# A change to a kernel

A Trainium2 kernel in raw Bass. Each change is traced through the code before it is run; then its result is given, and at the end why.

## The inputs

From the reference program:

~~~python
D_MODEL = 1024
BATCH = 1
SEQ = 256
DEPTH = 2
GRID_W = 64
CTX_LEN = 256
ATT_HEADS = 8
ATT_KV_HEADS = 2
ATT_HEAD_DIM = 64
ATT_GROUP = ATT_HEADS // ATT_KV_HEADS
WINDOW = 128
ATT_BLOCK = 128
ATT_SPAN = ATT_BLOCK + 2 * WINDOW
ROPE_THETA = 10000.0
ML_HEADS = 4
ML_QK_DIM = 64
ML_V_DIM = 128
ML_CHUNK = 64
ML_CONV = 5
GATE_CAP = 15.0
ATT_WIDTH = ATT_HEADS * ATT_HEAD_DIM
ATT_KV_WIDTH = ATT_KV_HEADS * ATT_HEAD_DIM
ML_QK_WIDTH = ML_HEADS * ML_QK_DIM
ML_WIDTH = ML_HEADS * ML_V_DIM
ML_GATES = 4 * ML_HEADS
MIX_WIDTH = ATT_WIDTH + ML_WIDTH
SPLIT_SIZES = (ATT_WIDTH, ATT_KV_WIDTH, ATT_KV_WIDTH, ML_QK_WIDTH, ML_QK_WIDTH, ML_WIDTH, ML_WIDTH, ML_GATES)
IN_WIDTH = ATT_WIDTH + 2 * ATT_KV_WIDTH + 2 * ML_QK_WIDTH + 2 * ML_WIDTH + ML_GATES
FFN_DIM = 2816
N_EXPERTS = 8
TOP_K = 2
EPS = 1e-6
HEAD_DIM = 64
N_MIX_HEADS = D_MODEL // HEAD_DIM
CONV_WIDTH = D_MODEL // 4
CONV_GROUPS = CONV_WIDTH // HEAD_DIM
RET_HEADS = (N_MIX_HEADS - CONV_GROUPS) // 2
def setup_inputs(seed=0):
    out = dict(first_inputs(seed))
    for name, value in second_inputs(seed + 1).items():
        if name != "x":
            out[name + "_2"] = value
    return out
def setup_inputs(seed=0):
    import zlib
    import numpy as np
    out = dict(_drawn_inputs(seed))
    spreads = {}
    factors = {'norm1_g': 3.488,
     'norm2_g': 3.143,
     'conv_b': 7.092,
     'attn_sink': 8.0,
     'g_att': 5.706,
     'g_ml': 7.583,
     'b_router': 8.0,
     'rel_bias_2': 5.198}
    for name, (base, spread) in spreads.items():
        noise = np.random.default_rng([zlib.crc32(name.encode()), seed]).standard_normal(out[name].shape)
        drawn = base * np.exp(spread * noise) if base else spread * noise
        out[name] = jnp.asarray(drawn.astype(out[name].dtype))
    for name, factor in factors.items():
        out[name] = (out[name] * factor).astype(out[name].dtype)
    return out
~~~

## The kernel

This version passes the check below. Parts that the changes do not touch are left out, as marked.

~~~python
import math
import numpy as np
import concourse.bass as bass
from concourse import mybir
from contextlib import ExitStack
F32 = mybir.dt.float32
F32R = mybir.dt.float32r
BF16 = mybir.dt.bfloat16
ALU = mybir.AluOpType
ACT = mybir.ActivationFunctionType
AX = mybir.AxisListType
RING = 4
SLOT = 2048
UNITS = 3
UNIT = 1024
FF = 2816
# ... lines 17 to 23 stand in the diff
def param_layout():
# ... lines 25 to 31 left out
    at, out = 0, {}
# ... lines 33 to 42 left out
    at, out = 0, {}
# ... lines 44 to 47 left out
def constants():
# ... lines 49 to 122 left out
    B[:, :128] = np.eye(128)
# ... lines 124 to 132 stand in the diff
            self.value[k] = self.n
        for t in free:
            self.value["free", t] = self.n
        return self.sem, 1
# ... lines 137 to 139 left out
    def at(self, *key):
        if self.known:
            return self.sem, self.value[key]
        return self.sem, 0
# ... lines 144 to 148 left out
    def wait_ge(self, sem, value):
        if self.seen.get(id(sem), 0) < value:
            self.seen[id(sem)] = value
            self.e.wait_ge(sem, value)
# ... lines 153 to 166 left out
def schedule():
# ... lines 168 to 170 left out
        for _ in range(min(n, len(todo))):
# ... lines 172 to 174 left out
    def tok(*name, key, idx, cols):
        out.append(("tok", name, [((name, k), key, idx, [(128 * k, c0, w) for c0, w in cols]) for k in range(8)]))
    def split(*name, key, idx, c0, nk=8):
        groups = [range(k0, min(k0 + 8, nk)) for k0 in range(0, nk, 8)]
        out.append(("split", name, [((name, k0), key, idx, [(128 * k, c0, 128) for k in ks])
                                    for k0, ks in zip(range(0, nk, 8), groups)]))
    def duo(a, b, key, idx, ca, cb):
        out.append(("duo", (a, b), [((n, 0), key, idx, [(128 * k, c, 128) for k in range(8)]) for n, c in ((a, ca), (b, cb))]))
# ... lines 183 to 203 left out
    for l in range(2):
        out.append(("mix", l))
        i_att, rest = [0], list(REST)
        def more():
            if rest:
                out.append(("rest", l, rest.pop(0)))
        def beside(what, j):
            for _ in range(BESIDE[l][what][j]):
                out.append(("att", l, i_att[0]))
                i_att[0] += 1
                more()
        def project(*name, pumped=0, **more):
            gemm(*name, key="w_in", idx=(l,), **more)
            if l == 0:
                pump(pumped)
            out.append(("evict", name))
        if l == 0:
            for j in range(4):
                project("cp", l, j, c0=768 + 128 * j, pumped=(2, 1, 1, 1)[j])
# ... lines 223 to 247 stand in the diff
                out.append(("vm", l, part, tb))
                if (part, tb) == (0, 0):
                    for _ in range(6):
                        more()
                beside("vm", 4 * part + tb)
        for m in range(4):
# ... lines 254 to 260 stand in the diff
        while rest:
            more()
# ... lines 263 to 318 left out
        key, ix = "w_in_2", (l,)
# ... lines 320 to 391 left out
REST = ["g0", "g1", "g2", "g3", "lf_exp", "lf_ln", "lf_neg", "on",
# ... lines 393 to 398 left out
    for st in steps:
# ... lines 400 to 403 left out
class Stream:
    def __init__(self, steps):
        self.at, self.plan, self.held, self.n = {}, [], [], 0
# ... lines 407 to 416 stand in the diff
            if st[0] == "pump":
                pieces = [(st, "w_mod.T", (st[1],), [(128 * st[2], 0, 1024)])]
            elif isinstance(st[-1], list):
                pieces = st[-1]
            else:
                continue
            for name, key, idx, parts in pieces:
                w = sum(p[2] for p in parts)
                if used + w > SLOT:
# ... lines 426 to 431 stand in the diff
                    self.unit[name] = len(self.units)
                    self.units.append(name)
                    self.stage_of.append(stage)
                    self.last.append(stretch)
                for r, c, w_ in parts:
# ... lines 437 to 443 stand in the diff
    W = Stream(steps)
    with ctx:
        def sb(name, cols, dt=F32):
            return ctx.enter_context(nc.sbuf_tensor(name, [128, cols], dt))
        def sem(name):
            return ctx.enter_context(nc.semaphore(name))
        sums = Signal(sem("sums_done"))
        vec = Signal(sem("vector_done"))
        act = Signal(sem("scalar_done"))
        pool = Signal(sem("pool_done"))
        hi_ready = Signal(sem("weights_high"))
        lo_ready = Signal(sem("weights_low"))
        s_ring = [sem(f"ring_loaded{i}") for i in range(RING)]
# ... lines 457 to 463 left out
        b_in = nc.dram_tensor("in_b", [128, 384], F32, kind="ExternalInput").ap()
# ... lines 465 to 470 stand in the diff
        with nc.sbuf_tensor("YSl", [128, 2048], F32R) as YSlt:
            pass
        CD = sb("constd", 2048)
        CB = sb("constb", 384, BF16)
        with nc.sbuf_tensor("XTr", [128, 8 * 512], F32R) as XTr:
            pass
        XT = sb("XT", 8 * 512)
        with nc.sbuf_tensor("HTr", [128, 8 * 512], F32R) as HTr:
            pass
        HT = sb("HT", 8 * 512)
# ... lines 481 to 487 left out
        def share(*tensors):
            with ExitStack() as part:
                return [part.enter_context(nc.sbuf_tensor(n_, [128, w_], d_)) for n_, w_, d_ in tensors]
        CROW, JUNK, arena = share(("CROW", 2048, F32), ("JUNK", 2048, BF16), ("arena", 24432, F32))
        _, _, G0, AS0, HH0, GSH0, GSL0, _, UH0, UL0 = share(
# ... lines 493 to 498 stand in the diff
            ("GTx", 1024, F32), ("PKx", 512, F32R), ("SCx", 512, F32R))
        UH2, UL2, XHt, XLt, arena2 = share(("UH2", UNITS * UNIT, F32R), ("UL2", UNITS * UNIT, F32R),
                                           ("XH", 2048, F32R), ("XL", 2048, F32R), ("arena2", 17700, F32))
        keep = [("k0", UNITS * UNIT, F32R), ("k1", UNITS * UNIT, F32R), ("k2", 2048, F32R), ("k3", 2048, F32R)]
        _, _, _, _, Gh2, Gl2, CV = share(*keep, ("Gh2", NF * 256, F32R), ("Gl2", NF * 256, F32R), ("CV", 2624, F32))
        banks = [ctx.enter_context(nc.psum_tensor(f"bank{i}", [128, 512], F32)) for i in range(8)]
        players, _ = param_layout()
        clay, _ = const_layout()
# ... lines 507 to 528 left out
        H = view(HT, 0, 8, 512)
# ... lines 530 to 544 left out
        V_A = view(arena, 4096, 4, 128)
# ... lines 546 to 548 left out
        V_M = view(arena, 9728, 4, 4, 129)
# ... lines 550 to 580 left out
        GK = view(small, 160, 4, 16)
        G = view(G0, 0, NF, 512)
        AS = view(AS0, 0, 2, 512)
# ... lines 584 to 589 stand in the diff
        HTh = view(HTK, 0, 2, 1024)
# ... lines 591 to 604 left out
        XH, XL = view(XHt, 0, 8, 256), view(XLt, 0, 8, 256)
# ... lines 606 to 632 left out
        def largest_expert(e):
# ... lines 634 to 649 stand in the diff
            return [(2 * hp + r, c, qb) for c in range(l, 2) for hp in range(4) for qb in range(2) for r in range(2)]
# ... lines 651 to 664 left out
                if ("free", prior[tile]) in signal.value:
                    w.wait_ge(*signal.at("free", prior[tile]))
            return banks[bank[tile]]
        def take(w, tile):
            assign(tile)
            return cleared(w, tile)
        def give(*tiles):
            for t in tiles:
                order.append(bank[t])
        def psum(tile):
            return banks[bank.get(tile, 0)]
# ... lines 676 to 690 left out
        def tensor_program(e):
            w = Lane(e)
            def mm(out, lhsT, rhs, start, stop):
                return e.matmul(out, lhsT, rhs, start=start, stop=stop, skip_group_check=True)
            def idle(b, n):
                for _ in range(n):
                    mm(b[:, 0:384], IB, CB[:, 0:384], True, True)
            def side_by_side(st, dsts, starts, hi, lo, ready):
                us = [unit(p[0]) for p in st[2]]
                for u, _, _ in us:
                    w.wait_ge(*lo_ready.at(u))
                for k in range(8):
                    w.wait_ge(*ready(k))
                    c = slice(128 * k, 128 * k + 128)
                    for n_, (u, wh, wl) in enumerate(us):
                        mm(dsts[n_], wh[:, c], hi(k), k == 0 and starts[n_], False)
                        mm(dsts[n_], wh[:, c], lo(k), False, False)
# ... lines 708 to 729 stand in the diff
                b = take(w, tile)
# ... lines 731 to 751 left out
            def project(st, rhs, n):
                tile, pieces = st[1], st[2]
                b = psum(tile) if pieces[0][0][1] else take(w, tile)
                for p in pieces:
                    k = p[0][1]
                    w.wait_ge(*loaded(p[0]))
                    w.wait_ge(*act.at("n1", tile[1], k))
                    i = mm(b[:, 0:n], wap(p[0]), rhs(k), k == 0, k == 7)
                if k == 7:
                    i.then_inc(*sums.up(tile))
                    give(tile)
            def by_token(st, tiles, lhs, width):
                for tb, tile in enumerate(tiles):
                    b = take(w, tile)
                    for k, p in enumerate(st[2]):
                        w.wait_ge(*loaded(p[0]))
# ... lines 768 to 773 stand in the diff
                for n_, p in enumerate(pieces):
                    u, wh, wl = unit(p[0])
                    w.wait_ge(*lo_ready.at(u))
# ... lines 777 to 785 left out
                    i.then_inc(*sums.up(("unit", u), *([tile] if n_ == len(pieces) - 1 else [])))
# ... lines 787 to 838 left out
            def beside(l, name):
                if name[0] == "g":
                    gi = int(name[1])
                    tile = ("g", l, gi)
                    b = take(w, tile)
                    w.wait_ge(s_load[3], 16)
                    w.wait_ge(*act.at("gate", l))
                    mm(b[0:4, :], con("sel", 4 * gi, 4, 16), GR[0:16, :], True, True).then_inc(*sums.up(tile))
                    give(tile)
                elif name == "emt_mm":
                    b = take(w, ("emt", l))
                    w.wait_ge(*act.at("em", l))
                    for t in range(2 * l, 4):
                        for d in range(2):
                            c0 = 8 * t + 4 * d
                            op = mm(b[:, c0:c0 + 4], BC[0:4, d, 128 * t:128 * t + 128], con("I", 0, 4, 4), True, True)
                    op.then_inc(*sums.up(("emt", l)))
                    give(("emt", l))
                elif name == "uc_mm":
                    b = take(w, ("uc", l))
                    w.wait_ge(*vec.at("u", l))
                    for d in range(2):
                        for s in range(4):
                            c0 = 16 * d + 4 * s
                            op = mm(b[:, c0:c0 + 4], LF[0:4, d, 128 * s:128 * s + 128], con("I", 0, 4, 4), True, True)
                    op.then_inc(*sums.up(("uc", l)))
                    give(("uc", l))
                elif name == "ends_mm":
                    b = take(w, ("ends", l))
                    w.wait_ge(*vec.at("ends", l))
                    mm(b[:, 0:32], con("one", 0, 128, 4), view(arena, 15888, 32)[0:4, :], True,
                       True).then_inc(*sums.up(("ends", l)))
                    give(("ends", l))
            def join_part(l, m, ks):
                t0 = 256 * l
                tile = ("wo", l, m)
                for k in ks:
                    p = (tile, k)
                    w.wait_ge(*loaded(p))
# ... lines 878 to 881 left out
                    i = mm(psum(tile)[:, 0:512 - t0], wap(p), AT[:, k, t0:512] if k < 4 else H[:, k, t0:512], k == 0, k == 7)
# ... lines 883 to 903 stand in the diff
                w_ = slice(128 * m, 128 * m + 128)
# ... lines 905 to 917 left out
            def memory(l):
# ... lines 919 to 951 left out
                def states(p, d):
# ... lines 953 to 958 stand in the diff
                        if j == 0 or j > l:
                            take(w, tile)
                        w.wait_ge(*vec.at("ks", l, d, j))
# ... lines 962 to 1246 left out
            for st in steps:
# ... lines 1248 to 1276 left out
                elif kind == "turned":
                    b = psum(("turned",)) if l else take(w, ("turned",))
                    w.wait_ge(s_load[1], 16)
                    w.wait_ge(*act.at("rows", l))
# ... lines 1281 to 1284 left out
                        give(("turned",))
# ... lines 1286 to 1293 stand in the diff
                    if what in ("q", "om"):
# ... lines 1295 to 1341 left out
                elif kind == "duo":
                    what = st[1][0][0]
                    if what == "f1":
                        bs = [take(w, n_) for n_ in st[1]]
                        idle(bs[0], 18)
# ... lines 1347 to 1363 stand in the diff
                    for k in last[:2]:
                        w.wait_ge(*vec.at("cl", l, k))
                    out_block(l, range(4), last[:2])
                    w.wait_ge(*vec.at("cl", l, last[2]))
# ... lines 1368 to 1373 left out
                    tile = ("vm", l, part, tb)
# ... lines 1375 to 1398 left out
                    memory(l)
# ... lines 1400 to 1408 stand in the diff
                    elif what == "u1":
# ... lines 1410 to 1519 left out
        def scalar_program(e):
# ... lines 1521 to 1523 left out
            def copy(out, in_):
                return e.copy(out, in_)
            def apply(out, in_, func, bias=0.0, scale=1.0):
                return e.activation(out, in_, func, bias=bias, scale=scale)
            def split_high(now, ahead=UNITS + 1):
                stage = W.stage_of[now]
# ... lines 1530 to 1535 stand in the diff
                    done_hi[0] += 1
# ... lines 1537 to 1549 left out
                    apply(SQ[:, 1 + (k - 1) % 3 if k else 0, 0:n], src(k), ACT.Square).then_inc(*act.up(("square", tile, k)))
# ... lines 1551 to 1557 stand in the diff
                        if u >= t0:
                            apply(H[:, k, u:v], H[:, k, u:v], ACT.Identity, bias=MD(l)[:, 8 * shift + k, c:c + 1],
# ... lines 1560 to 1566 stand in the diff
            def attend(l, i):
                tiles = tiles1(l)
# ... lines 1569 to 1634 left out
                              scale=DEN[:, g, t:t + 1]).then_inc(*act.up(("first", l, h), free=[tile]))
# ... lines 1636 to 1658 left out
                    tile = ("st", l, p, d, l)
# ... lines 1660 to 1793 left out
            for st in steps:
# ... lines 1795 to 1819 left out
                elif kind == "mix":
# ... lines 1821 to 1829 stand in the diff
                    t0 = 256 * l
# ... lines 1831 to 1852 left out
                elif kind == "swap":
# ... lines 1854 to 1856 left out
                    copy(KZ[64:128, 1, :], b[64:128, :]).then_inc(*act.up(("kz", l, 1)))
                    copy(KZ[0:64, 2, :], b[0:64, :]).then_inc(*act.up(("kz", l, 2), free=[("swap", l)]))
                elif kind == "tok":
                    l = st[1][1]
                    for tb in range(4):
# ... lines 1862 to 1867 stand in the diff
                        evict(st, V_M[:, tb, 2 * part:2 * part + 2, 0:128], psum(st)[:, 0:256].rearrange("p (h c) -> p h c", h=2))
# ... lines 1869 to 1872 left out
                elif kind == "gate_out":
                    t0 = 256 * l
                    for m in range(4):
                        w.wait_ge(*act.at("om", l, m))
                        apply(OM[:, m, t0:512], OM[:, m, t0:512], ACT.Sigmoid).then_inc(*act.up(("sig", l, m)))
                elif kind == "memory":
                    memory(l)
                elif kind == "ffn":
# ... lines 1881 to 1883 left out
# ... lines 1884 to 1892 stand in the diff
# ... lines 1893 to 2019 left out
        def vector_program(e):
# ... lines 2021 to 2024 left out
            def tt(out, a, b, op):
                return e.tensor_tensor(out, a, b, op)
# ... lines 2027 to 2032 left out
# ... lines 2033 to 2038 stand in the diff
# ... lines 2039 to 2044 left out
            def normalised(what, l, t0, ks=range(8)):
                n = 512 - t0
                wide = ("wide", ("stat", l, {"n1": "n1g", "n2": "n2g"}[what]))
                w.wait_ge(*sums.at(*wide))
                for k in ks:
                    tt(H[:, k, t0:512], X[:, k, t0:512], psum(wide)[:, 0:n], ALU.mult).then_inc(
                        *vec.up((what + "m", l, k), free=[wide]))
# ... lines 2052 to 2077 left out
            def evict(tile, out, in_, key=None):
                w.wait_ge(*sums.at(*tile))
                e.tensor_copy(out, in_).then_inc(*vec.up(key or tile, free=[tile]))
# ... lines 2081 to 2261 left out
                               ALU.mult).then_inc(*vec.up(("ks", l, d, j), free=[tile]))
# ... lines 2263 to 2272 left out
                        tile = ("st", l, p, d, j)
# ... lines 2274 to 2386 left out
                e.tensor_copy(TW[:, :, :, 1:2], con("tok").unsqueeze(2).unsqueeze(3).to_broadcast([128, 2, 8, 1])).then_inc(
                    *vec.up(("tw",)))
# ... lines 2389 to 2546 left out
            for st in steps:
# ... lines 2548 to 2557 left out
                elif kind == "first_sums":
                    tile = ("stat", 0, "n1g")
                    for k in range(1, 8):
# ... lines 2561 to 2563 left out
                        tt(H[:, 0, :], H[:, 0, :], H[:, k, :], ALU.add).then_inc(*vec.up(("added", tile, k)))
                elif kind == "turned" and l:
# ... lines 2566 to 2569 left out
                    gain(0, "n1g", 1)
# ... lines 2571 to 2578 stand in the diff
                        w.wait_ge(s_load[3], 16)
# ... lines 2580 to 2613 left out
                elif kind == "ffn":
# ... lines 2615 to 2619 left out
                    for k in range(10):
                        if k < 8:
                            tt(H[:, k, :], X[:, k, :], psum(wide)[:, :], ALU.mult).then_inc(*vec.up(("n2m", 0, k), free=[wide]))
                        if k >= 2:
                            w.wait_ge(*act.at("hh", k - 2))
# ... lines 2625 to 2632 stand in the diff
                        product2(st[1][1], 0)
                    elif st[1][0] == "u3":
                        low2(st[1][1], st[1][2] - 1)
                elif kind == "ffn_gate":
                    m = l
                    w.wait_ge(*act.at("silu", m))
                    w.wait_ge(*sums.at("f3", m))
                    tt(G[:, m, :], AS[:, m % 2, :], psum(("f3", m))[:, :], ALU.mult).then_inc(*vec.up(("g", m), free=[("f3", m)]))
# ... lines 2641 to 2786 left out
                        tile = ("wo2", l, p)
# ... lines 2788 to 2792 left out
                            *vec.up(("wo2", l, 2 * p), ("wo2", l, 2 * p + 1), free=[tile]))
# ... lines 2794 to 2810 left out
        def gpsimd_program(e):
# ... lines 2812 to 2841 left out
            for st in single(steps):
# ... lines 2843 to 2857 left out
                elif kind == "mix":
                    if l == 1:
                        running_sum(("stat", 1, "n1g"), 512, SQN)
                        w.wait_ge(*sums.at("stat", 1, "n1g"))
                    clear(arena[:, 11792:13872], "clear", l, 2)
# ... lines 2863 to 2868 stand in the diff
                    clear(arena[:, 14864:15888], "mxz", l)
                    w.wait_ge(*vec.at("u", l))
                    clear(arena[:, 11792:12816], "since", l)
                elif kind == "ffn_gate" and 5 <= l < 11:
# ... lines 2873 to 2879 left out
                elif kind == "block2":
                    if l:
                        w.wait_ge(*sums.at("d2", 0, 7))
                    else:
                        for engine in (sums, vec, act):
                            w.wait_ge(*engine.at("bar", "second"))
# ... lines 2886 to 2888 left out
                elif kind == "up2":
                    w.wait_ge(*vec.at("xl", l, "mid", 7))
                    clear(CV[:, 0:516], "pad", l)
        def sync_program(e):
# ... lines 2893 to 2911 stand in the diff
        signals = (sums, vec, act, pool, hi_ready, lo_ready)
# ... lines 2913 to 2976 left out
    for key, idx, r0, c0, w, n, off in plan:
# ... lines 2978 to 2987 left out
~~~

## The check

Each version is built for the chip and then run in the instruction-level simulator with its race detector on. The run must end, and the outputs must be finite and agree with the reference within bounds. A version can fail by a data race, a semaphore race, a deadlock, NaN or inf, wrong values, a read of memory that it has not written, or a refusal by the build. The simulator fills memory that was never written with NaN and refuses most reads of bytes that still belong to an earlier tile.

## Change 1, to the kernel above

~~~diff
--- before.py
+++ after.py
@@ -17,7 +17,7 @@
 NF = FF // 128
 NEG = -1.0e30
 BESIDE = ({"vm": (0, 2, 2, 2, 3, 3, 3, 3), "om": (2, 3, 2, 3, 2, 2, 2, 3)},
-          {"vm": (0, 1, 1, 1, 1, 2, 2, 2), "om": (1, 2, 1, 2, 1, 1, 1, 2)})
+          {"vm": (1, 3, 3, 3), "om": (1, 2, 1, 2, 1, 2, 1, 2)})
 EPS = 1e-6
 LN_EPS = 1e-5
 ALPHA = (2.0 * 2) ** 0.25
@@ -124,9 +124,11 @@
     B[:, 128:256] = np.where(p[None] > p[:, None], NEG, 0)
     B[:, 256:384] = np.where(p[None] < p[:, None], NEG, 0)
     return C, B
+ALLS=[]
 class Signal:
     def __init__(self, sem):
         self.sem, self.n, self.value, self.known = sem, 0, {}, False
+        ALLS.append(self)
     def up(self, *keys, free=()):
         self.n += 1
         for k in keys:
@@ -223,25 +225,48 @@
                 if j:
                     out.append(("rest", l, f"conv{j - 1}"))
         else:
-            out.append(("conv_in", l, [((("cp", l, j), k), "w_in", (l,), [(128 * k, 768 + 128 * j, 128)])
-                                       for j in range(4) for k in range(8)]))
-            for j in range(4):
+            duo(("cp", l, 2), ("cp", l, 3), "w_in", (l,), 1024, 1152)
+            out.append(("evict", ("cp", l, 2)))
+            out.append(("evict", ("cp", l, 3)))
+            for j in range(2):
+                split("cp", l, j, key="w_in", idx=(l,), c0=768 + 128 * j)
                 out.append(("evict", ("cp", l, j)))
         for m in range(4):
-            project("q", l, m, c0=128 * m, pumped=(1, 2, 2, 2)[m])
+            if l:
+                split("q", l, m, key="w_in", idx=(l,), c0=128 * m)
+                out.append(("evict", ("q", l, m)))
+            else:
+                project("q", l, m, c0=128 * m, pumped=(1, 2, 2, 2)[m])
             for name in ((("conv3",), ("convs",), (), ()), (("conv0", "conv1"), ("conv2", "conv3"), ("convs",), ()))[l][m]:
                 out.append(("rest", l, name))
-        project("kf", l, c0=512, pumped=2)
+        if l:
+            split("kf", l, key="w_in", idx=(l,), c0=512)
+            out.append(("evict", ("kf", l)))
+        else:
+            project("kf", l, c0=512, pumped=2)
         for m in range(5):
             out.append(("rope", l, m))
-        tok("va", l, key="w_in", idx=(l,), cols=((640, 128), (2304, 16)))
         if l == 0:
+            tok("va", l, key="w_in", idx=(l,), cols=((640, 128), (2304, 16)))
             pump(2)
+        else:
+            for ks in ((0, 1, 2), (3, 4, 5), (6, 7)):
+                name = ("vg", l, 0, ks[0])
+                out.append(("rows1", l, 0, ks, [(name, "w_in", (l,), [(128 * k, c, n) for k in ks
+                                                                      for c, n in ((640, 128), (2304, 16), (1280, 128))])]))
         out.append(("gates", l))
         out.append(("evict", ("gate", l)))
         out.append(("swap", l))
         out.append(("rest", l, "mxz"))
-        for part in range(2):
+        for j in range(4 * l):
+            ks = (2 * j, 2 * j + 1)
+            name = ("vg", l, 1, ks[0])
+            out.append(("rows1", l, 1, ks, [(name, "w_in", (l,), [(128 * k, 1408, 384) for k in ks])]))
+            if j == 0:
+                for _ in range(6):
+                    more()
+            beside("vm", j)
+        for part in range(2 - 2 * l):
             out.append(("tokw", ("vm", l, part), [((("vm", l, part), k), "w_in", (l,), [(128 * k, 1280 + 256 * part, 256)])
                                                   for k in range(8)]))
             for tb in range(4):
@@ -254,7 +279,11 @@
             name = ("om", l, m)
             pieces = [((name, k), "w_in", (l,), [(128 * k, 1792 + 128 * m, 128)]) for k in range(8)]
             for half in range(2):
-                out.append(("gemm", name, pieces[4 * half:4 * half + 4]))
+                if l:
+                    out.append(("split", name, [((name, 4 * half), "w_in", (l,), [(128 * k, 1792 + 128 * m, 128)
+                                                                                 for k in range(4 * half, 4 * half + 4)])]))
+                else:
+                    out.append(("gemm", name, pieces[4 * half:4 * half + 4]))
                 if half:
                     out.append(("evict", name))
                 beside("om", 2 * m + half)
@@ -407,10 +436,14 @@
         self.unit, self.units, self.stage_of, self.first, self.last = {}, [], [], {}, []
         used = SLOT
         stage, stretch = None, 0
+        self.place, self.turn, self.earlier = [], [], []
         for st in single(steps):
-            if st[0] in ("ffn", "route", "second", "ahead"):
+            if st[0] in ("ffn", "route", "second", "ahead") or st == ("mix", 1):
                 stretch += 1
                 self.first[st] = len(self.units)
+            if st == ("mix", 1):
+                stage = "mixed"
+                self.first[stage] = len(self.units)
             if st[0] in ("ffn", "route", "second"):
                 stage = st[0]
                 self.first[stage] = len(self.units)
@@ -426,6 +459,11 @@
                     used = 0
                     self.n += 1
                     self.held.append([])
+                    place = self.place[-1] + 1 if self.place else 0
+                    place = 0 if place >= (RING - 1 if stage == "mixed" else RING) else place
+                    self.earlier.append(max((n for n, p in enumerate(self.place) if p == place), default=None))
+                    self.turn.append(self.place.count(place))
+                    self.place.append(place)
                 self.at[name] = (self.n - 1, used, w)
                 self.held[-1].append((st[0], name))
                 if st[0] in SPLITS:
@@ -437,7 +475,7 @@
                     self.plan.append((key, idx, r, c, w_, self.n - 1, used))
                     used += w_
         self.last = [len(self.last) - self.last[::-1].index(s) for s in self.last]
-SPLITS = ("split", "duo", "rows2", "wo2", "f2", "up", "down")
+SPLITS = ("split", "duo", "rows1", "rows2", "wo2", "f2", "up", "down")
 def build(nc, np_cols, nc_cols):
     ctx = ExitStack()
     steps = schedule()
@@ -465,6 +503,8 @@
         w_in = nc.dram_tensor("in_w", [W.n, 128, SLOT], F32, kind="ExternalInput").ap()
         out_d = nc.dram_tensor("out_y", [128, 8 * 256], F32, kind="ExternalOutput").ap()
         scratch = nc.dram_tensor("bias_scratch", [6, 128, 384], F32, kind="Internal").ap()
+        with nc.sbuf_tensor("ring_rounded", [128, RING * SLOT], F32R) as ring_:
+            pass
         ring = sb("ring", RING * SLOT)
         PR = sb("params", np_cols)
         CS = sb("consts", nc_cols - 2048)
@@ -493,6 +533,7 @@
             ("CROW0", 2048, F32), ("JUNK0", 2048, BF16), ("G0", NF * 512, F32), ("AS0", 1024, F32), ("HH0", 4096, F32R),
             ("GSH0", 1024, F32R), ("GSL0", 1024, F32R), ("gap0", 368, F32), ("UH0", UNITS * UNIT, F32R),
             ("UL0", UNITS * UNIT, F32R))
+        HHC, _, HHG = share(("HHC", 3072, F32R), ("under", 17168, F32), ("HHG", 1024, F32R))
         UH1, UL1, HGh, HGl, GhE, GlE, HTK, ASx, GTx, PKx, SCx = share(
             ("UH1", UNITS * UNIT, F32R), ("UL1", UNITS * UNIT, F32R), ("HGh", 2048, F32R), ("HGl", 2048, F32R),
             ("Gh", NF * 256, F32R), ("Gl", NF * 256, F32R), ("HTK", 2048, F32R), ("ASx", 1024, F32),
@@ -584,6 +625,7 @@
         GSH, GSL = view(GSH0, 0, 2, 512), view(GSL0, 0, 2, 512)
         HH, HL = view(HH0, 0, 8, 512), view(HTr, 0, 8, 512)
         rb = view(BIAS, 768, 128)
+        HHM = [HHC[:, 512 * k:512 * k + 512] for k in range(6)] + [HHG[:, 512 * k:512 * k + 512] for k in range(2)]
         def staged(k):
             return (HH[:, 0, :], HH[:, 1, :]) if k == NF - 1 else (GSH[:, k % 2, :], GSL[:, k % 2, :])
         toe = bass.AP(scratch.tensor, 127, [[383, 128], [128 * 384, 6], [1, 256]])
@@ -634,16 +676,39 @@
             return e.value_load(CNT[0:1, 0:1], min_val=0, max_val=256)
         def wap(piece, c=0, w=None):
             n, off, full = W.at[piece]
-            o = (n % RING) * SLOT + off + c
+            o = W.place[n] * SLOT + off + c
             return ring[:, o:o + (full if w is None else w)]
         def loaded(piece):
             n = W.at[piece][0]
-            return s_ring[n % RING], 16 * (n // RING + 1)
+            return s_ring[W.place[n]], 16 * (W.turn[n] + 1)
+        def released(w, n):
+            for kind, name in W.held[n]:
+                if kind in SPLITS and W.stage_of[W.unit[name]] == "mixed":
+                    w.wait_ge(*sums.at("unit", W.unit[name]))
+                elif kind in SPLITS:
+                    w.wait_ge(*lo_ready.at(W.unit[name]))
+                elif kind == "pump":
+                    w.wait_ge(*vec.at(*name))
+                elif kind == "rows":
+                    w.wait_ge(*sums.at("rows", name[1], name[2] // 4))
+                elif kind == "gemm":
+                    w.wait_ge(*sums.at(*name[0]))
+                else:
+                    w.wait_ge(*sums.at(*name[0], 3))
+        def by_pool(u):
+            name = W.units[u]
+            return W.stage_of[u] == "mixed" and (name[0] == "vg" and name[2] == 1 or name[0][0] == "om")
+        def low_at(u):
+            return pool.at("low", u) if by_pool(u) else lo_ready.at(u)
         def unit(piece):
             u = W.unit[piece]
             stage = W.stage_of[u]
             i = (u - W.first[stage]) % UNITS
             w = W.at[piece][2]
+            if stage == "mixed":
+                n, off, _ = W.at[piece]
+                o = W.place[n] * SLOT + off
+                return u, (YSlt[:, 512:512 + w], ring_[:, 3 * SLOT:3 * SLOT + w], ring_[:, 3 * SLOT + UNIT:3 * SLOT + UNIT + w])[i], ring_[:, o:o + w]
             hi_, lo_ = UNIT_MEM[stage]
             return u, hi_[:, UNIT * i:UNIT * i + w], lo_[:, UNIT * i:UNIT * i + w]
         def tiles1(l):
@@ -708,22 +773,22 @@
                         i = mm(dsts[n_], wl[:, c], hi(k), False, k == 7)
                         if k == 7:
                             i.then_inc(*sums.up(("unit", u), st[1][n_]))
-            def low_parts_later(st, dsts, starts, l, what):
+            def low_parts_later(st, dsts, starts, high, low, high_at, low_part_at):
                 us = [unit(p[0]) for p in st[2]]
                 for u, _, _ in us:
                     w.wait_ge(*lo_ready.at(u))
                 for k in range(10):
                     if k < 8:
-                        w.wait_ge(*act.at("xh", l, what, k))
+                        w.wait_ge(*high_at(k))
                         c = slice(128 * k, 128 * k + 128)
                         for n_, (u, wh, wl) in enumerate(us):
-                            mm(dsts[n_], wh[:, c], XH[:, k, :], k == 0 and starts[n_], False)
-                            mm(dsts[n_], wl[:, c], XH[:, k, :], False, False)
+                            mm(dsts[n_], wh[:, c], high(k), k == 0 and starts[n_], False)
+                            mm(dsts[n_], wl[:, c], high(k), False, False)
                     if k >= 2:
-                        w.wait_ge(*vec.at("xl", l, what, k - 2))
+                        w.wait_ge(*low_part_at(k - 2))
                         c = slice(128 * (k - 2), 128 * (k - 2) + 128)
                         for n_, (u, wh, wl) in enumerate(us):
-                            i = mm(dsts[n_], wh[:, c], XL[:, k - 2, :], False, k == 9)
+                            i = mm(dsts[n_], wh[:, c], low(k - 2), False, k == 9)
                             if k == 9:
                                 i.then_inc(*sums.up(("unit", u), st[1][n_]))
             def moments(tile, nblk, nt, src):
@@ -768,6 +833,43 @@
                         i = mm(b[:, 0:width], lhs(k, tb), wap(p[0]), k == 0, k == 7)
                     i.then_inc(*sums.up(tile))
                     give(tile)
+            def mixed(st, t0):
+                tile, (piece, _, _, parts) = st[1], st[2][0]
+                k0 = piece[1]
+                b = psum(tile) if k0 else take(w, tile)
+                u, wh, wl = unit(piece)
+                w.wait_ge(*low_at(u))
+                for j in range(len(parts)):
+                    k = k0 + j
+                    c = slice(128 * j, 128 * j + 128)
+                    w.wait_ge(*vec.at("lm", k))
+                    mm(b[:, 0:512 - t0], wh[:, c], HHM[k][:, t0:512], k == 0, False)
+                    mm(b[:, 0:512 - t0], wh[:, c], HL[:, k, t0:512], False, False)
+                    i = mm(b[:, 0:512 - t0], wl[:, c], HHM[k][:, t0:512], False, k == 7)
+                i.then_inc(*sums.up(("unit", u), *([tile] if k == 7 else [])))
+                if k == 7:
+                    give(tile)
+            def values_by_token(st):
+                _, l, part, ks, pieces = st
+                n = (272, 384)[part]
+                tiles = [("vg", l, part, tb) for tb in range(4)]
+                if ks[0] == 0:
+                    for tile in tiles:
+                        take(w, tile)
+                u, wh, wl = unit(pieces[0][0])
+                w.wait_ge(*low_at(u))
+                for j, k in enumerate(ks):
+                    c = slice(n * j, n * j + n)
+                    w.wait_ge(*vec.at("lm", k))
+                    for tb in range(4):
+                        t = slice(128 * tb, 128 * tb + 128)
+                        dst = psum(tiles[tb])[:, 0:n]
+                        mm(dst, HHM[k][:, t], wh[:, c], k == 0, False)
+                        mm(dst, HHM[k][:, t], wl[:, c], False, False)
+                        i = mm(dst, HL[:, k, t], wh[:, c], False, k == 7)
+                i.then_inc(*sums.up(("unit", u), *(tiles if k == 7 else [])))
+                if k == 7:
+                    give(*tiles)
             def by_halves(st, tile, dst, hi, lo, ready):
                 pieces = st[2]
                 done = 0
@@ -883,21 +985,6 @@
                 if ks[-1] == 7:
                     i.then_inc(*sums.up(tile))
                     give(tile)
-            def conv_in(l):
-                t0 = 256 * l
-                tiles = [("cp", l, j) for j in range(4)]
-                bs = [take(w, tile) for tile in tiles]
-                idle(bs[0], 12)
-                for k in range(8):
-                    w.wait_ge(*act.at("n1", l, k))
-                    for j in range(4):
-                        u = t0 if j < 2 else 0
-                        p = (tiles[j], k)
-                        w.wait_ge(*loaded(p))
-                        i = mm(bs[j][:, 0:512 - u], wap(p), H[:, k, u:512], k == 0, k == 7)
-                        if k == 7:
-                            i.then_inc(*sums.up(tiles[j]))
-                give(*tiles)
             def down_part(k, m):
                 _, wh, wl = unit(("f2", k))
                 gh, gl = staged(k)
@@ -953,6 +1040,8 @@
                     w.wait_ge(*pool.at("ones", l))
                     w.wait_ge(*act.at("vm", l, 1, 2))
                     w.wait_ge(*vec.at("vm", l, 1, 3))
+                    if l:
+                        w.wait_ge(*vec.at("vm", l, 0, 3))
                     for j in range(3):
                         s = ORDER[d][j]
                         tile = ("st", l, p, d, max(j, l))
@@ -1286,8 +1375,6 @@
                 elif kind == "mix" and l == 1:
                     last_moments(("stat", 1, "n1g"), 4, SQN, 8)
                     spread_root(("stat", 1, "n1g"), 4, 4)
-                elif kind == "conv_in":
-                    conv_in(l)
                 elif kind == "gemm":
                     what, l = st[1][0], st[1][1]
                     t0 = 256 * l
@@ -1347,17 +1434,25 @@
                         side_by_side(st, [b[:, :] for b in bs], (True, True), lambda k: HH[:, k, :], lambda k: HL[:, k, :],
                                      lambda k: vec.at("hl", k))
                         give(*st[1])
+                    elif what == "cp":
+                        bs = [take(w, n_) for n_ in st[1]]
+                        idle(bs[0], 12)
+                        low_parts_later(st, [b[:, :] for b in bs], (True, True), lambda k: HHM[k], lambda k: HL[:, k, :],
+                                        lambda k: act.at("hm", k), lambda k: vec.at("lm", k))
+                        give(*st[1])
                     elif what == "u1":
                         l = st[1][0][1]
                         b = take(w, ("u", l, 0))
                         idle(b, 12)
-                        low_parts_later(st, (b[:, 0:256], b[:, 256:512]), (True, False), l, "mid")
+                        low_parts_later(st, (b[:, 0:256], b[:, 256:512]), (True, False), lambda k: XH[:, k, :], lambda k: XL[:, k, :],
+                                        lambda k: act.at("xh", l, "mid", k), lambda k: vec.at("xl", l, "mid", k))
                         give(("u", l, 0))
                     else:
                         l = st[1][0][1]
                         bs = [take(w, n_) for n_ in st[1]]
                         idle(bs[0], 12)
-                        low_parts_later(st, [b[:, 0:256] for b in bs], (True, True), l, "in")
+                        low_parts_later(st, [b[:, 0:256] for b in bs], (True, True), lambda k: XH[:, k, :], lambda k: XL[:, k, :],
+                                        lambda k: act.at("xh", l, "in", k), lambda k: vec.at("xl", l, "in", k))
                         give(*st[1])
                 elif kind == "wo2_end":
                     last = CAT_ORDER[5:]
@@ -1400,9 +1495,13 @@
                 elif kind == "ffn":
                     last_moments(("stat", 0, "n2g"), 4)
                     spread_root(("stat", 0, "n2g"), 4, 4)
+                elif kind == "rows1":
+                    values_by_token(st)
                 elif kind == "split":
                     what = st[1][0]
-                    if what in ("f1", "f3"):
+                    if what in ("cp", "q", "kf", "om"):
+                        mixed(st, 0 if what == "kf" else 256)
+                    elif what in ("f1", "f3"):
                         b = take(w, st[1])
                         by_halves(st, st[1], b[:, :], lambda k: HH[:, k, :], lambda k: HL[:, k, :], lambda k: vec.at("hl", k))
                         give(st[1])
@@ -1530,6 +1629,8 @@
                 while done_hi[0] < min(now + ahead, W.last[now]):
                     u, hi, _ = unit(W.units[done_hi[0]])
                     w.wait_ge(*loaded(W.units[u]))
+                    if stage == "mixed" and u == W.first[stage] + 1:
+                        released(w, max(n for n in range(W.at[W.units[u]][0]) if W.place[n] == RING - 1))
                     if u - W.first[stage] >= UNITS:
                         w.wait_ge(*sums.at("unit", u - UNITS))
                     copy(hi, wap(W.units[u])).then_inc(*hi_ready.up((u,)))
@@ -1551,7 +1652,7 @@
             def root(tile, nt):
                 w.wait_ge(*vec.at("recip", tile))
                 apply(TOK[:, 0:nt], TOK[:, 0:nt], ACT.Sqrt).then_inc(*act.up(("root", tile)))
-            def modulated(what, l, shift, name, t0, parts=False):
+            def modulated(what, l, shift, name, t0, parts=None, key=None):
                 for k in range(8):
                     w.wait_ge(*vec.at(what + "m", l, k))
                     for c, (u, v) in ((0, (256, 512)), (1, (0, 256))):
@@ -1560,7 +1661,7 @@
                                   scale=MSV(l, name)[:, k, c:c + 1]).then_inc(*act.up((what, l, k)))
                     if parts:
                         w.wait_ge(*act.now())
-                        copy(HH[:, k, :], H[:, k, :]).then_inc(*act.up(("hh", k)))
+                        copy(parts(k), H[:, k, :]).then_inc(*act.up((key, k)))
             def evict(tile, out, in_, key=None):
                 w.wait_ge(*sums.at(*tile))
                 copy(out, in_).then_inc(*act.up(key or tile, free=[tile]))
@@ -1821,9 +1922,13 @@
                     if l == 1:
                         tile = ("stat", 1, "n1g")
                         running_squares(tile, 512, lambda k: X[:, k, :], range(8), lambda k: vec.at("f2", k), SQN)
+                        split_high(W.first["mixed"], UNITS)
                         root(tile, 4)
                     w.wait_ge(*vec.at("gain", l, "n1g"))
-                    modulated("n1", l, 0, "n1g", 0)
+                    if l:
+                        modulated("n1", l, 0, "n1g", 0, lambda k: HHM[k], "hm")
+                    else:
+                        modulated("n1", l, 0, "n1g", 0)
                 elif kind == "evict":
                     tile = st[1]
                     what, l = tile[0], tile[1]
@@ -1862,6 +1967,18 @@
                         evict(("va", l, tb), V_A[:, tb, :], psum(("va", l, tb))[:, 0:128])
                         copy(GK[:, tb, :], psum(("va", l, tb))[:, 128:144]).then_inc(
                             *act.up(("gates", l, tb), free=[("va", l, tb)]))
+                elif kind == "rows1":
+                    _, l, part, ks, pieces = st
+                    split_high(unit(pieces[0][0])[0], UNITS - 1)
+                    if ks[-1] == 7 and part == 0:
+                        for tb in range(4):
+                            evict(("vg", l, 0, tb), V_A[:, tb, :], psum(("vg", l, 0, tb))[:, 0:128], ("va", l, tb))
+                            copy(GK[:, tb, :], psum(("vg", l, 0, tb))[:, 128:144]).then_inc(
+                                *act.up(("gates", l, tb), free=[("vg", l, 0, tb)]))
+                    elif ks[-1] == 7:
+                        for tb in (0, 2):
+                            evict(("vg", l, 1, tb), V_M[:, tb, 1:4, 0:128],
+                                  psum(("vg", l, 1, tb))[:, 0:384].rearrange("p (h c) -> p h c", h=3), ("vm", l, 1, tb))
                 elif kind == "vm":
                     _, l, part, tb = st
                     if tb % 2 == 0:
@@ -1884,9 +2001,10 @@
                     split_high(W.first["ffn"], UNITS)
                     root(tile, 4)
                     w.wait_ge(*vec.at("gain", 0, "n2g"))
-                    modulated("n2", 0, 3, "n2g", 0, True)
+                    modulated("n2", 0, 3, "n2g", 0, lambda k: HH[:, k, :], "hh")
                 elif kind == "split":
-                    split_high(unit(st[2][-1][0])[0], UNITS + 1 if st[1][0] in ("f1", "f3") else UNITS)
+                    split_high(unit(st[2][-1][0])[0], {"f1": UNITS + 1, "f3": UNITS + 1, "om": UNITS - 1, "q": UNITS - 1, "cp": UNITS - 1,
+                                                       "kf": UNITS - 1}.get(st[1][0], UNITS))
                     if st[1][0] == "u1" and st[1][2] > 1:
                         gelu2(st[1][1], st[1][2] - 1)
                     elif st[1][0] == "u3" and st[1][2] == 1:
@@ -2033,6 +2151,9 @@
             def split_low(now, ahead=UNITS + 1):
                 while done_lo[0] < min(now + ahead, W.last[now]):
                     u, hi, lo = unit(W.units[done_lo[0]])
+                    if by_pool(u):
+                        done_lo[0] += 1
+                        continue
                     w.wait_ge(*hi_ready.at(u))
                     tt(lo, wap(W.units[u]), hi.bitcast(F32), ALU.subtract).then_inc(*lo_ready.up((u,)))
                     done_lo[0] += 1
@@ -2571,8 +2692,16 @@
                     normalised("n1", 0, 0, range(1, 8))
                 elif kind == "mix":
                     if l == 1:
+                        split_low(W.first["mixed"], 1)
                         inverse(("stat", 1, "n1g"), 4, 1.0 / 1024.0, EPS)
-                        normalised("n1", 1, 0)
+                        split_low(W.first["mixed"], 2)
+                        for k in range(10):
+                            if k < 8:
+                                normalised("n1", 1, 0, (k,))
+                            if k >= 2:
+                                w.wait_ge(*act.at("hm", k - 2))
+                                tt(HL[:, k - 2, :], H[:, k - 2, :], HHM[k - 2].bitcast(F32), ALU.subtract).then_inc(*vec.up(("lm", k - 2)))
+                        split_low(W.first["mixed"], UNITS)
                 elif kind == "rope":
                     m = st[2]
                     if (l, m) == (0, 0):
@@ -2625,8 +2754,20 @@
                             tt(HL[:, k - 2, :], H[:, k - 2, :], HH[:, k - 2, :].bitcast(F32),
                                ALU.subtract).then_inc(*vec.up(("hl", k - 2)))
                     split_low(W.first["ffn"], UNITS)
+                elif kind == "rows1":
+                    _, l, part, ks, pieces = st
+                    split_low(unit(pieces[0][0])[0], UNITS - 1)
+                    if ks[-1] == 7 and part == 0:
+                        for tb in range(4):
+                            w.wait_ge(*act.at("gates", l, tb))
+                            evict(("vg", l, 0, tb), V_M[:, tb, 0, 0:128], psum(("vg", l, 0, tb))[:, 144:272], ("vm", l, 0, tb))
+                    elif ks[-1] == 7:
+                        for tb in (1, 3):
+                            evict(("vg", l, 1, tb), V_M[:, tb, 1:4, 0:128],
+                                  psum(("vg", l, 1, tb))[:, 0:384].rearrange("p (h c) -> p h c", h=3), ("vm", l, 1, tb))
                 elif kind == "split":
-                    split_low(unit(st[2][-1][0])[0], UNITS + 1 if st[1][0] in ("f1", "f3") else UNITS)
+                    split_low(unit(st[2][-1][0])[0], {"f1": UNITS + 1, "f3": UNITS + 1, "om": UNITS - 1, "q": UNITS - 1, "cp": UNITS - 1,
+                                                      "kf": UNITS - 1}.get(st[1][0], UNITS))
                     if st[1][0] == "u1" and st[1][2] > 1:
                         product2(st[1][1], st[1][2] - 1)
                     elif st[1][0] == "u3" and st[1][2] == 1:
@@ -2863,6 +3004,10 @@
                     clear(arena[:, 7680:9728], "clear", l, 1)
                     clear(arena[:, 2048:4096], "clear", l, 0)
                     e.memset(V_M[:, :, :, 128:129], 1.0).then_inc(*pool.up(("ones", l)))
+                elif kind == "rows1" and st[2] == 1 or kind == "split" and l[0] == "om":
+                    u, hi, lo = unit(st[-1][0][0])
+                    w.wait_ge(*hi_ready.at(u))
+                    e.tensor_tensor(lo, wap(W.units[u]), hi.bitcast(F32), ALU.subtract).then_inc(*pool.up(("low", u)))
                 elif kind == "rest" and st[2] == "mxz":
                     w.wait_ge(*act.at("kz", l, 2))
                     w.wait_ge(*vec.at("kz", l, 3))
@@ -2893,19 +3038,12 @@
             w = Lane(e)
             e.dma_start(crow1.rearrange("p (c k) -> p c k", c=2), r_in.unsqueeze(0)).then_inc(s_load[5], 16)
             for n in range(W.n):
-                if n >= RING:
-                    for kind, name in W.held[n - RING]:
-                        if kind in SPLITS:
-                            w.wait_ge(*lo_ready.at(W.unit[name]))
-                        elif kind == "pump":
-                            w.wait_ge(*vec.at(*name))
-                        elif kind == "rows":
-                            w.wait_ge(*sums.at("rows", name[1], name[2] // 4))
-                        elif kind in ("gemm", "conv_in"):
-                            w.wait_ge(*sums.at(*name[0]))
-                        else:
-                            w.wait_ge(*sums.at(*name[0], 3))
-                e.dma_start(ring[:, (n % RING) * SLOT:(n % RING + 1) * SLOT], w_in[n]).then_inc(s_ring[n % RING], 16)
+                if W.earlier[n] is not None:
+                    released(w, W.earlier[n])
+                i = W.place[n]
+                if i == RING - 1 and n > W.at[W.units[W.first["mixed"]]][0]:
+                    w.wait_ge(*sums.at("unit", W.last[W.first["mixed"]] - 1))
+                e.dma_start(ring[:, i * SLOT:(i + 1) * SLOT], w_in[n]).then_inc(s_ring[i], 16)
         def begin():
             holder.clear()
             order[:] = range(8)
~~~

### Trace

1. Hunks in the diff's order.
   - `BESIDE[1]`: new attention counts; `ALLS` collects signals.
   - Schedule, `l == 1`: cp becomes a duo plus splits. q, kf and om become splits. va, the gates and vm become `rows1`, parts 0 and 1.
   - Stream: stage "mixed", `place`/`turn`/`earlier`, and slot 3 skipped while mixed.
   - `ring_rounded` (F32R) over `ring`; `HHC`/`HHG` over CROW, JUNK and the arena.
   - `wap`, `loaded`, `released`, `by_pool`, `low_at`, `unit`: high parts go in `YSlt` or slot 3, low parts in place.
   - TensorE: `mixed`, `values_by_token`, generic `low_parts_later`, `conv_in` removed, an extra vm wait in `memory`.
   - ScalarE and VectorE: high/low splitting, the `hm`/`lm` signals, `rows1` evictions.
   - GpSimd: low parts for part 1 and om. Sync: the reload rule.

2. Overlays. `ring_rounded` closes before `ring` opens and both hold 4*2048 four-byte columns, in the same pattern as `HTr`/`HT`, so they share bytes. HHC is 3072 words, which is CROW 2048 + JUNK 1024. HHG starts at 3072 + 17168 = 20240, arena column 17168, and ends at 18192. It overlaps GSH0/GSL0. ScalarE writes HHM[6] only after `vec.at("n1m", 1, 6)`, behind the moments over X after every f2 eviction. The FFN readers have finished. Arena views between 530 and 604 are partly unprinted, so other users of 17168..18192 are undecided.

3. Unit widths. Part 0 has at most 3*272 = 816 columns, part 1 has 2*384 = 768, the splits at most 1024. Each fits a UNIT half of slot 3 and `YSlt[:, 512:1536]`. Which constants lie in CD 512:1536 is not printed. Every new matmul has both operands F32R: HHM, HL, wh, wl.

4. Do in-place low parts meet a reload? `released` waits on `sums.at("unit", u)` for mixed units, after TensorE's last read. Slot 3 as scratch: ScalarE calls `released` before unit first+1, and sync waits for `W.last[...] - 1` before reloading place 3. Units from first+3 on wait for `sums.at("unit", u - UNITS)`. Whether the first mixed unit shares a slot with FFN pieces depends on unprinted steps.

5. `modulated` copies H[k] to HHM[k] and raises `("hm", k)`. VectorE waits on it, subtracts in place into HL and raises `("lm", k)`. TensorE waits on `lm`, which covers HHM too. In the duo, `hm` and `lm` are waited separately. The first three units are split on ScalarE before `root`, and their reads need only loads, so VectorE's early `split_low(first, 1)` and `(first, 2)` progress.

6. Shared PSUM bank in part 0: ScalarE reads columns 0:144 and VectorE 144:272. VectorE waits `act.at("gates", l, tb)`, raised by the last ScalarE read. No overlap. In layer 1 the evictions into head 0 of V_M are now all VectorE's, and `memory` gains `vec.at("vm", l, 0, 3)`. Heads 1..3 are tb 0, 2 on ScalarE and tb 1, 3 on VectorE, which match the waits on 2 and 3.

7. Attention counts for l = 1: before, 10 + 11 = 21; now 10 + 12 = 22, with 16 items. Does the extra call index past the list? `attend` is mostly unprinted, so this is open.

8. Part 1 and GpSimd. `by_pool(u)` is true for `("vg", 1, 1, ks0)`, so VectorE skips that unit and TensorE waits `pool.at("low", u)`. The only producer is the new GpSimd branch `kind == "rows1" and st[2] == 1`. Its operands are SBUF and legal. The question is what GpSimd does just before it.
   The schedule appends `("rest", l, "mxz")` directly before the part 1 loop. GpSimd's branch for that step is, contiguously: wait `act kz 2`, wait `vec kz 3`, `clear(arena[:, 14864:15888], "mxz", l)`, `w.wait_ge(*vec.at("u", l))`, `clear(arena[:, 11792:12816], "since", l)`. GpSimd thus waits for VectorE's `("u", 1)` before reaching the first `rows1` of part 1.

9. When does `("u", 1)` rise? `REST` begins g0, g1, g2, g3, lf_exp, lf_ln, lf_neg. `uc_mm` transposes `LF` after `vec.at("u", l)`, so u comes from gate rows built from the g tiles. Those are TensorE matmuls in `beside(l, "g0")` and on. They are issued through `more()`, and for l = 1 the first `more()` is inside `if j == 0:`, after the first part 1 `rows1` is appended. The earlier explicit rest entries are only conv steps and mxz. The line that raises `u` is not printed, but its place behind the gates follows from its use with LF and from REST's order.

10. Running the four queues at part 1, j = 0. TensorE: `values_by_token`, takes four banks, then `w.wait_ge(*low_at(u))` = pool low(u). GpSimd: still in mxz on `vec.at("u", 1)`. VectorE: after `split_low`, which skips the pool unit, it reaches rest g0 and needs `sums` for ("g", 1, 0). TensorE issues g0 only after `rows1`. The cycle is TensorE -> GpSimd -> VectorE -> TensorE. A TensorE matmul cannot pass the earlier one: the Trainium skill's "TensorE: Matmul & The Clock Gate" states matmuls start and complete in program order, with only weight loads pulled ahead.
    In the earlier kernel GpSimd's early wait on u was harmless, because nothing TensorE needed before the gates came behind it. Now the low part does.

11. Could the wait already be satisfied by layer 0's u? `vec.at("u", l)` is keyed by l = 1, and the count is recorded at the l = 1 rise. It is not.

12. Weighing. The cycle in step 10 lies on every schedule and precedes the om units and all outputs. Steps 3, 4 and 7 leave possible faults, none shown by printed lines. The forecast is that the kernel stops at the first part 1 `rows1`, with GpSimd waiting for u, TensorE for the low part and VectorE for the gate tiles.

Verdict before the run: it deadlocks (chance of passing: 7 in 100).

### Result

The version deadlocked.

~~~text
DeadlockException: Deadlock detected!
simulate(): machine quiescent with 76 timeline(s) still parked — deadlock:
  core 0 I-24038: parked on SemWait { wait: SyncWait { sync_type: semaphore, id: 100, ant_name: Some("sums_done"), wait_mode: sem_ge_imm, wait_value: Some(288), wait_reg: None }, receive_overhead_ns: 7 }
  core 0 I-30163: parked on SemWait { wait: SyncWait { sync_type: semaphore, id: 100, ant_name: Some("sums_done"), wait_mode: sem_ge_imm, wait_value: Some(289), wait_reg: None }, receive_overhead_ns: 8 }
[cut]
~~~

## Trying a fix

Step 10 names this cycle. Its parked waits on "sums_done" fit I-24038 (288) and I-30163 (289), though the cut message names neither engines nor tiles. Layer 1's "since" clear must move behind "u" without preceding the low parts; GpSimd's "uc_mm" step supplies that place.

~~~diff
--- before.py
+++ after.py
@@ -3013,4 +3013,8 @@
                     w.wait_ge(*vec.at("kz", l, 3))
                     clear(arena[:, 14864:15888], "mxz", l)
+                    if l == 0:
+                        w.wait_ge(*vec.at("u", l))
+                        clear(arena[:, 11792:12816], "since", l)
+                elif kind == "rest" and l == 1 and st[2] == "uc_mm":
                     w.wait_ge(*vec.at("u", l))
                     clear(arena[:, 11792:12816], "since", l)
~~~

GpSimd can now make the first part 1 low part before u exists, so TensorE reaches the gate matmuls. The wait for u still guards the clear, and each layer clears once. The unprinted reader of "since" likely stands near "uc_mm"; if it stands well before it, another cycle is possible. The bank collisions, ring reuse and arena overlays left open in the trace may also hide a second fault, but passing is more likely than not. Chance of passing: 64 in 100.

The patched version passed the check.

The pass confirms that the layer 1 cycle is gone and that no reader of "since" closes another; it was not run on a chip. The patch cures the fault: both waits stay, layer 0 keeps its order, and GpSimd still makes the low parts. It gives up only the layer 1 clear's early place. That "since" is read near "uc_mm" was a guess at left-out lines. Two sentences of the try need correcting. Step 10 holds one wait on "sums_done", VectorE's, so the two shown cannot both belong to its cycle, and the printed part of the message shows neither TensorE's wait nor GpSimd's. The trace also left no bank collision open: step 6 found that the two engines' reads do not overlap.

## Why change 1 failed

The rule comes from the code: GpSimd takes its steps in program order, so work that another engine needs must not stand behind a wait whose producer depends on a later step of that engine. Before the change these lines were safe because TensorE needed no low part from GpSimd here, so GpSimd could sit in `mxz` until u rose. The semaphore waits are real instructions, so a chip would hang too (not run).

The trace in hindsight. The forecast before the first run was right, and steps 8 to 10 decided it. Step 5 leaves out a wait beside "their reads need only loads": the copy of unit first+1 also calls `released(...)`, as step 4 had said. Step 9 inferred where u rises, and step 10 placed the wait for the g tile on VectorE; both rested on left-out lines. The open doubts of steps 2, 3, 4 and 7 (overlay users, CD contents, the first shared slot, 22 attention calls) stand unchanged in the patched version, so they fail nothing in this check; for the chip that settles nothing.

To carry over. When work that one engine waits for is moved onto another engine's queue, check every wait that stands earlier on that queue and whether its producer depends on steps that the waiting engine issues after the new need.
